# Hybrid convolution and attention block followed by top-four mixture of experts

A Trainium2 kernel in raw Bass, and a series of changes to it. Each change is traced through the code, then its result is given.

The kernel runs 256 tokens through gated convolution and attention branches, then through 32 experts with four chosen per token. Each engine has its own instruction stream. Semaphores order the streams: `bank_full` and `bank_free` count the successive uses of PSUM banks 0 to 3, and `w_hi_ready` and `w_lo_ready` count the halves of the high and low parts of the streamed dense weights. Expert weights alternate between two up buffers and two down buffers, which the sync engine refills once counts such as `up_done` and `down_done` show that the old expert's tiles are finished with them. In the expert phase bank 0 is `UP`, bank 1 `ROWS`, bank 2 `GA` and bank 3 `YB`. The PE runs one tile of 32 slots per item, and the table `cum` gives each expert's first item and the item after its last.

## The inputs

The reference program's inputs, by name, type and shape:

~~~text
x: float32 [1, 256, 1024]
norm1_g: float32 [1, 1024]
w_in: float32 [1, 1024, 4608]
b_gates: float32 [1, 2048]
conv_dw: float32 [1, 31, 512]
conv_dw_b: float32 [1, 512]
conv_ln_g: float32 [1, 512]
conv_ln_b: float32 [1, 512]
w_conv_out: float32 [1, 512, 1024]
q_norm_g: float32 [1, 64]
k_norm_g: float32 [1, 64]
w_attn_out: float32 [1, 512, 1024]
w_out: float32 [1, 1024, 1024]
norm2_g: float32 [1, 1024]
w_router: float32 [1, 1024, 32]
b_router: float32 [1, 32]
w_up_gate: float32 [1, 32, 1024, 2048]
b_up_gate: float32 [1, 32, 2048]
w_down: float32 [1, 32, 1024, 1024]
b_down: float32 [1, 32, 1024]
~~~

## The kernel

This version passes the check below. Parts that the changes do not touch are left out, as marked.

~~~python
import concourse.bass as bass
from concourse import mybir
from contextlib import ExitStack
F32 = mybir.dt.float32
F32R = mybir.dt.float32r
I32 = mybir.dt.int32
U32 = mybir.dt.uint32
ALU = mybir.AluOpType
ACT = mybir.ActivationFunctionType
AX = mybir.AxisListType
P = 128
T = 256
MT = T // P
D = 1024
KD = D // P
CC = 512
KC = CC // P
TAPS = 31
HEADS = 8
HD = 64
E = 32
TOPK = 4
FF = 1024
LIMIT = 7.0
ALPHA = 1.702
EPS = 1e-6
SLOTS = 32
REP = P // SLOTS
WIDE = 64
MAX_TILES = T // SLOTS
ITEMS = TOPK * T // SLOTS + E
T_FIRST, T_EXPERT, T_TILE, T_ORDER = 0, E + 1, E + 1 + ITEMS, E + 1 + 2 * ITEMS
T_LEAD = T_ORDER + E
TABLE = T_LEAD + 1
WIDE_FIRST, WIDE_EVERY = 7, 4
GROUPS = 9
UPS = 2
DOWNS = 1
DOWNK = KD // DOWNS
UPK = KD // UPS
FAR = 1e30
def hybrid_block(nc, x, norm1_g, w_in, b_gates, conv_dw, conv_dw_b, conv_ln_g, conv_ln_b, w_conv_out,
# ... lines 43 to 45 left out
    with ctx:
        def sb(name, shape, dt=F32):
            return ctx.enter_context(nc.sbuf_tensor(name, shape, dt))
        def sem(name):
            return ctx.enter_context(nc.semaphore(name))
        def sb_placed(name, columns):
            t = sb(name, [P, columns])
            return t, nc.sbuf_base - 4 * columns
        UP_EVEN, EVEN_AT = sb_placed("up_even", KD * 2 * FF)
        UP_ODD, ODD_AT = sb_placed("up_odd", KD * 2 * FF)
        DOWN_EVEN, DOWN_AT = sb_placed("down_even", KD * D)
        DOWN_ODD, ODD_DOWN_AT = sb_placed("down_odd", KD * D)
        up = [r[:, :].rearrange("p (k n) -> p k n", k=KD) for r in (UP_EVEN, UP_ODD)]
        down = [r[:, :].rearrange("p (k n) -> p k n", k=KD) for r in (DOWN_EVEN, DOWN_ODD)]
        REG_U, REG_E = DOWN_ODD[:, 0:2048], DOWN_ODD[:, 4096:8192]
        E_AT = ODD_DOWN_AT + 4 * 4096
        REG_H = sb("reg_h", [P, 2048])
        REG_M = sb("reg_m", [P, 1280])
        REG_R = sb("reg_r", [P, 1152])
        slots = [REG_E, DOWN_EVEN[:, 0:4096], DOWN_EVEN[:, 4096:8192]]
        def part(name, at, column, n):
            return nc.alloc_sbuf_tensor_at(name, [P, n], F32R, offset=at + 4 * column)
# ... lines 68 to 75 left out
        def tmp(at, n, **kw):
            v = UP_ODD[:, at:at + n]
            return v.rearrange("p (a b) -> p a b", **kw) if kw else v
# ... lines 79 to 98 left out
        def features(m):
            return hx[:, m, :].rearrange("t (f k) -> t k f", k=KD)
# ... lines 101 to 108 left out
        ACT_A, ACT_B, ACT_C = [REG_M[:, 256 * i:256 * i + 256] for i in range(3)]
        actT = REG_R[:, 896:1152].rearrange("p (r s) -> p r s", r=KD)
        XT = REG_R[:, 0:KD * SLOTS].rearrange("p (k s) -> p k s", k=KD)
# ... lines 112 to 159 left out
        hotT = sb("hotT", [P, MT, P], F32R)
        bgc = par[:, 0:16]
        dwb, lng, lnb = par[:, 16:20], par[:, 20:24], par[:, 24:28]
        qg, kg = par[:, 28:29], par[:, 29:30]
        bank = [ctx.enter_context(nc.psum_tensor(f"bank{i}", [P, 512], F32)) for i in range(8)]
        UP, ROWS, GA, YB = bank[0:4]
        GT = ROWS[2 * E:4 * E, T:2 * T]
        def up_columns(a, k, q):
            return up[a][:, k, :].rearrange("p (g f) -> p g f", g=2)[:, :, 256 * q:256 * q + 256]
        S_BANKS, T_BANK, O_BANK = bank[4:6], bank[6], bank[7]
        PAR_BANK, RSTD_BANK = bank[4:6]
        acc = bank[4:8]
        def sems(names):
            return [sem(n) for n in names.split()]
# ... lines 174 to 207 left out
        ATT_W, CONV_W, OUT_W = GROUPS, GROUPS + 1, GROUPS + 2
# ... lines 209 to 216 left out
        def w_parts(i):
            k = stream[i][1].shape[1]
            return [t[:, :].rearrange("p (k n) -> p k n", k=k) for t in (w_hi[i % 2], w_lo[i % 3])]
        def half_of(i, w, b):
            if i >= OUT_W:
                return w[:, b * KD // 2:(b + 1) * KD // 2, :]
            n = w.shape[2] // 2
            return w[:, :, b * n:(b + 1) * n]
        def arrived(eng, i):
            eng.wait_ge(slot_in[i % 3], 16 * (i // 3 + (1 if i % 3 else 0)))
        U_XT = 0
        U_G = U_XT + 4
        def group_use(i, b):
            b += 2 * i
            return U_G + b + (b > 15) + (b > 16)
        U_MEAN, U_VAR = U_G + 16, U_G + 18
        U_ATT = U_G + 2 * GROUPS + 2
        U_CONV = U_ATT + 4
        U_OUT = U_CONV + 4
        U_U2T = U_OUT + 4
        U_LOG = U_U2T + 4
        U_TAB = U_LOG + 1
        U_WIDE = U_TAB + 2
        U_KEYS = U_TAB + 4
        U_TURN = U_TAB + 6
        U_ENDS = U_TAB + 8
        U_ITEMS = U_TAB + 10
        SCORES = 2
        EXPS = SCORES + 1
        LAST_USE = [group_use(i, 1) for i in range(GROUPS)] + [U_ATT + 3, U_CONV + 3, U_OUT + 1, U_OUT + 3]
        def full(eng, u):
            eng.wait_ge(bank_full[u % 4], u // 4 + 1)
        def freed(eng, u):
            eng.wait_ge(bank_free[u % 4], u // 4 + 1)
        def used(eng, i):
            full(eng, LAST_USE[i])
        @block.sync
        def _(sp):
            for m in range(MT):
                sp.dma_start(hx[:, m, :], x[m * P:(m + 1) * P, :]).then_inc(x_in[m], 16)
            def up_part(a, c, n):
                return (UP_EVEN, UP_ODD)[a][:, n * c:n * c + n]
            def down_part(a, c, n):
                return (DOWN_EVEN, DOWN_ODD)[a][:, n * c:n * c + n]
            def load_up(a, c, e):
                n = 4 * FF
                sp.dma_start(up_part(a, c, n), w_up_gate[e, :, :].rearrange("(p k) n -> p (k n)", k=KD)[:, n * c:n * c + n]
                             ).then_inc(up_in[a][c // 2], 16)
            def load_up_row(a, k, e):
                n = 2 * FF
                sp.dma_start(up_part(a, k, n), w_up_gate[e, :, :].rearrange("(p k) n -> p (k n)", k=KD)[:, n * k:n * k + n]
                             ).then_inc(up_in[a][k // UPK], 16)
            def load_down(a, c, e):
                n = 2 * D
                sp.dma_start(down_part(a, c, n), w_down[e, :, :].rearrange("(p r) n -> p (r n)", r=KD)[:, n * c:n * c + n]
                             ).then_inc(down_in[a][0], 16)
            for i, (src, dst) in enumerate(stream):
                if i >= 3:
                    used(sp, i - 3)
                if i == 0:
# ... lines 277 to 280 left out
                    for r, src in ((28, q_norm_g), (29, k_norm_g)):
                        sp.dma_start(rows[r:r + 1, :].rearrange("r (h d) -> r h d", h=2),
                                     src.rearrange("(r h d) -> r h d", r=1, h=1).to_broadcast([1, 2, HD])).then_inc(par_in, 16)
                else:
                    sp.dma_start(dst, src).then_inc(slot_in[i % 3], 16)
# ... lines 286 to 290 left out
                if i == CONV_W:
                    sp.wait_ge(pv_done, HEADS)
                    load_up(1, 3, 1)
                    sp.wait_ge(cv_done, 1)
# ... lines 295 to 311 left out
            used(sp, OUT_W + 1)
            load_up_row(0, 1, 0)
            load_up(0, 2, 0)
            load_down(1, 3, 1)
            full(sp, U_LOG)
            load_down(1, 0, 1)
            def expert_of(t):
                return sp.value_load(cum[0:1, bass.ds(t + T_ORDER, 1)], min_val=0, max_val=E - 1)
            def items_before(t):
                return sp.value_load(cum[0:1, bass.ds(t + T_FIRST, 1)], min_val=1, max_val=ITEMS - 1)
            def fetch_up(a, e, items):
                n = UPK * 2 * FF
                for c in range(UPS):
                    sp.wait_ge(up_done[c], items)
                    sp.dma_start(up_part(a, c, n), w_up_gate[bass.ds(e, 1), :, :].rearrange("e (p k) n -> p (e k n)", k=KD)[:, n * c:n * c + n]
                                 ).then_inc(up_in[a][c], 16)
            def fetch_up_sooner(a, e, items):
                n = UPK // 2 * 2 * FF
                for c in range(2 * UPS):
                    sp.wait_ge(*((up_quarter, items) if c == 0 else (up_done[c // 2], items)))
                    sp.dma_start(up_part(a, c, n), w_up_gate[bass.ds(e, 1), :, :].rearrange("e (p k) n -> p (e k n)", k=KD)[:, n * c:n * c + n]
                                 ).then_inc(up_in[a][c // 2], 16)
            def fetch_down(a, e, items):
                n = DOWNK * D
                for c in range(DOWNS):
                    sp.wait_ge(down_done[c], items)
                    sp.dma_start(down_part(a, c, n), w_down[bass.ds(e, 1), :, :].rearrange("e (p r) n -> p (e r n)", r=KD)[:, n * c:n * c + n]
                                 ).then_inc(down_in[a][c], 16)
            def fetch_last_down(a, e, items):
                n = 2 * D
                sp.wait_ge(down_done[DOWNS - 1], items)
                for c in range(4):
                    sp.dma_start(down_part(a, c, n), w_down[bass.ds(e, 1), :, :].rearrange("e (p r) n -> p (e r n)", r=KD)[:, n * c:n * c + n]
                                 ).then_inc(last_in[c], 16)
            def fetch(t, a, down, up=fetch_up):
                items = items_before(t - 1)
                e = expert_of(t)
                up(a, e, items)
                down(a, e, items)
            sp.wait_ge(lead_ready, 1)
            lead = sp.value_load(cum[0:1, T_LEAD:T_LEAD + 1], min_val=1, max_val=ITEMS - 1)
            sp.wait_ge(order_ready, 1)
            third = expert_of(2)
            fetch_up_sooner(0, third, lead)
            fetch_down(0, third, lead)
            sp.wait_ge(cum_ready, 1)
            fetch(3, 1, fetch_down)
            with sp.Fori(2, E // 2 - 1) as pair:
                for a in range(2):
                    fetch(sp.snap(2 * pair + a), a, fetch_down)
            fetch(E - 2, 0, fetch_down)
            fetch(E - 1, 1, fetch_last_down)
# ... lines 364 to 368 left out
        def _(pool):
# ... lines 370 to 392 left out
            pool.wait_ge(expert_const, 2)
            nc.gpsimd.tensor_scalar(later[:], exp_col[:, 1:2], 2.0, None, ALU.is_ge).then_inc(expert_const, 1)
            nc.gpsimd.memset(steps_over[:], 1.0).then_inc(expert_const, 1)
            nc.gpsimd.memset(quarter_of[:], 0.0).then_inc(pool_step, 1)
# ... lines 397 to 408 left out
        def _(act):
            steps = [0]
            def step(ins):
                steps[0] += 1
                ins.then_inc(act_step, 1)
                act.wait_ge(act_step, steps[0])
# ... lines 415 to 426 left out
            for b in range(4):
                freed(act, U_XT + b)
            nc.scalar.activation(u_r[0], uT, ACT.Identity).then_inc(u_hi_ready, 1)
            def weights_high(i, b):
                if i == 0:
                    for c in range(4):
                        act.wait_ge(g0_in[c], 16)
                else:
                    arrived(act, i)
                nc.scalar.activation(half_of(i, w_parts(i)[0], b), half_of(i, stream[i][1], b), ACT.Identity).then_inc(w_hi_ready, 1)
            weights_high(0, 1)
            for b in range(2):
                weights_high(1, b)
            for b in range(2):
                u = U_G + b
                full(act, u)
                nc.scalar.activation(aT[:, 2 * b:2 * b + 2, :], bank[u % 4][:].rearrange("p (a b) -> p a b", a=2),
                                     ACT.Identity).then_inc(bank_free[u % 4], 1)
                weights_high(2, b)
            for b in range(2):
# ... lines 447 to 451 left out
            for i, t in enumerate((qn, kn)):
                for m in range(MT):
                    u = U_G + 4 + 2 * i + m
                    full(act, u)
                    nc.scalar.activation(t[:, m, :], bank[u % 4][:], ACT.Identity).then_inc(q_copied, 1)
                    for h in range(HEADS):
                        c = i * 16 + m * 8 + h
# ... lines 459 to 463 left out
                    weights_high(4 + i, m)
            nc.scalar.activation(rqk[:], ssqk[:], ACT.Sqrt, bias=epst[:], scale=1.0 / HD).then_inc(qk_std, 1)
            for m in range(MT):
                u = U_G + 8 + m
                full(act, u)
                nc.scalar.activation(vv[:, m, :], bank[u % 4][:], ACT.Identity).then_inc(bank_free[u % 4], 1)
                weights_high(6, m)
            def gate_bank(b, func):
                u = group_use(5, b)
                full(act, u)
                for c in range(2):
                    k = 2 * b + c
                    ins = nc.scalar.activation(gates[:, k, :], bank[u % 4][:, c * T:(c + 1) * T], func, bias=bgc[:, k:k + 1])
                ins.then_inc(bank_free[u % 4], 1)
            for i in range(16):
                if i % 2 == 1 and i < 13:
                    gate_bank((i - 1) // 2, ACT.Identity)
                if i in (2, 4, 6, 8):
                    b = i // 2 - 1
                    weights_high(7 + b // 2, b % 2)
                if i == 12:
                    for b in range(2):
                        weights_high(ATT_W, b)
                h = i - EXPS
                if 0 <= h < HEADS:
                    act.wait_ge(nmx_ready, h + 1)
                    s = sc[h % 3]
                    nc.scalar.activation(s[:, 0:P], s[:, 0:P], ACT.Exp, bias=nmx[:, h % 2, 0:1], scale=HD ** -0.5,
                                         accum_out=sm[:, h % 2, 0:1]).then_inc(exp_done, 1)
                    nc.scalar.activation(s[:, P:3 * P], s[:, P:3 * P], ACT.Exp, bias=nmx[:, h % 2, 1:2], scale=HD ** -0.5,
                                         accum_out=sm[:, h % 2, 1:2]).then_inc(exp_done, 1)
                h = i - EXPS - 1
                if 0 <= h < HEADS:
                    act.wait_ge(rsm_ready, h + 1)
                    s = sc[h % 3]
                    nc.scalar.activation(s[:, 0:P], s[:, 0:P], ACT.Identity, scale=rsm[:, h % 2, 0:1]).then_inc(p_scaled, 1)
                    nc.scalar.activation(s[:, P:3 * P], s[:, P:3 * P], ACT.Identity, scale=rsm[:, h % 2, 1:2]).then_inc(p_scaled, 1)
                h = i - EXPS - 2
                if 0 <= h < HEADS:
# ... lines 503 to 505 left out
                    nc.scalar.activation(pT[h % 2], T_BANK[:, 0:384].rearrange("p (a b) -> p a b", a=3),
                                         ACT.Identity).then_inc(t_read, 1)
                c, odd = divmod(i - EXPS - 4, 2)
                if 0 <= c < KC and not odd:
                    act.wait_ge(pv_done, 2 * c + 2)
                    nc.scalar.activation(ao_r[0][:, c, :], O_BANK[:, 0:T], ACT.Identity).then_inc(o_hi, 1)
            for b in range(6):
                freed(act, group_use(5, b))
            nc.scalar.activation(gates[:, 0:12, :], gates[:, 0:12, :], ACT.Sigmoid).then_inc(gates_ready, 1)
            full(act, U_VAR)
            nc.scalar.activation(std_c, bank[U_VAR % 4][:, 0:T], ACT.Sqrt, bias=epst[:], scale=1.0 / CC).then_inc(bank_free[U_VAR % 4], 1)
            gate_bank(6, ACT.Sigmoid)
            gate_bank(7, ACT.Sigmoid)
            weights_high(CONV_W, 0)
            act.wait_ge(norm_ready, 1)
            for c in range(KC):
                nc.scalar.activation(sq[:, c, :], xc[:, c, :], ACT.Sigmoid, bias=lnb[:, c:c + 1], scale=lng[:, c:c + 1]).then_inc(sig_ready, 1)
            for b in range(2):
                act.wait_ge(cT_ready, b + 1)
                nc.scalar.activation(cv_r[0][:, 2 * b:2 * b + 2, :], cv[:, 2 * b:2 * b + 2, :], ACT.Identity).then_inc(cv_hi, 1)
            weights_high(CONV_W, 1)
            full(act, U_ATT + 3)
            for b in range(2):
                weights_high(OUT_W, b)
            for b in range(4):
                act.wait_ge(mix_ready, b + 1)
                if b == 0:
                    full(act, LAST_USE[GROUPS - 1])
                nc.scalar.activation(u_r[0][:, 2 * b:2 * b + 2, :], mixT[:, 2 * b:2 * b + 2, :], ACT.Identity).then_inc(mix_hi, 1)
            full(act, U_CONV + 3)
            for b in range(2):
# ... lines 537 to 558 left out
            with act.Fori(0, items) as n:
                act.wait_ge(clip_ready, n + 1)
                nc.scalar.activation(ACT_B, ACT_A, ACT.Sigmoid, scale=ALPHA).then_inc(sigm_ready, 1)
                act.wait_ge(down_done[DOWNS - 1], n + 1)
                act.wait_ge(hotT_ready, n + 2)
                act.wait_ge(scattered, n + 1)
                for half in range(2):
                    r = slice(half * 64, half * 64 + 64)
                    nc.scalar.activation(ys[0:64, half, :], YB[r, :], ACT.Identity, scale=gslot[r, :]).then_inc(y_high, 1)
            for half, done in enumerate((scattered_left, scattered)):
                act.wait_ge(done, items + 1)
                nc.scalar.activation(outs[:, 0, 512 * half:512 * half + 512], acc[half][:], ACT.Identity).then_inc(out_first, 1)
                act.wait_ge(out_first, half + 1)
                act.dma_start(out[0:P, 512 * half:512 * half + 512], outs[:, 0, 512 * half:512 * half + 512]).then_inc(out_sem, 16)
        @block.vector
        def _(dve):
            steps = [0]
            def done(ins):
                steps[0] += 1
                ins.then_inc(dve_step, 1)
                return steps[0]
            def step(ins):
                dve.wait_ge(dve_step, done(ins))
            nc.vector.memset(ys[:].bitcast(F32), 0.0).then_inc(y_ready, 2)
            nc.vector.memset(hotT[:].bitcast(F32), 0.0).then_inc(hotT_ready, 1)
# ... lines 584 to 597 left out
            dve.wait_ge(u_hi_ready, 1)
            nc.vector.tensor_tensor(u_r[1], uT, u_r[0].bitcast(F32), ALU.subtract).then_inc(u_lo_ready, 1)
            def weights_low(i, b):
                hi, lo = w_parts(i)
                dve.wait_ge(w_hi_ready, 2 * i + b)
                nc.vector.tensor_tensor(half_of(i, lo, b), half_of(i, stream[i][1], b), half_of(i, hi, b).bitcast(F32),
                                        ALU.subtract).then_inc(w_lo_ready, 1)
            weights_low(0, 1)
            for b in range(2):
                weights_low(1, b)
            dve.wait_ge(par_full, 1)
            nc.vector.tensor_copy(par[:], PAR_BANK[:, 0:30]).then_inc(par_ready, 1)
            nc.vector.tensor_copy(dwT[:], PAR_BANK[:, 64:64 + KC * TAPS].rearrange("p (c w) -> p c w", c=KC)).then_inc(par_ready, 1)
            for b in range(2):
                weights_low(2, b)
            dve.wait_ge(par_ready, 2)
            dve.wait_ge(pool_const, 6)
            for b in range(2):
                for u in (U_G + b, U_G + 2 + b):
                    freed(dve, u)
                nc.vector.tensor_tensor(hp[:, 2 * b:2 * b + 2, TAPS - 1:], aT[:, 2 * b:2 * b + 2, :],
                                        sq[:, 2 * b:2 * b + 2, :], ALU.mult).then_inc(a_ready, 1)
                weights_low(3, b)
            dve.wait_ge(a_ready, 2)
            landed = [0] * KC
            def taps(first, end):
                for w in range(first, end):
                    for c in range(KC):
                        tap = hp[:, c, w:w + T]
                        if w == 0:
                            landed[c] = done(nc.vector.tensor_scalar(cv[:, c, :], tap, dwT[:, c, 0:1], dwb[:, c:c + 1], ALU.mult, ALU.add))
                        else:
                            dve.wait_ge(dve_step, landed[c])
                            ins = nc.vector.scalar_tensor_tensor(cv[:, c, :], tap, dwT[:, c, w:w + 1], cv[:, c, :], ALU.mult, ALU.add)
                            if w == TAPS - 1 and c == KC - 1:
                                ins.then_inc(cv_done, 1)
                            else:
                                landed[c] = done(ins)
            early_taps = 13
            taps(0, 5)
            weights_low(4, 0)
            taps(5, 6)
            weights_low(4, 1)
            taps(6, 10)
            for b in range(2):
# ... lines 643 to 648 left out
                v = t.rearrange("p m (h d) -> p (m h) d", d=HD)
                f = rqk[:, i * 16:i * 16 + 16].unsqueeze(2).to_broadcast([P, 16, HD])
                nc.vector.tensor_tensor(v, v, f, ALU.mult).then_inc(qk_scaled, 1)
            taps(10, 11)
            for b in range(2):
                weights_low(6, b)
            taps(11, 12)
            for j in range(4):
                i, m = divmod(j, 2)
                dve.wait_ge(qkT_full, j + 1)
                nc.vector.tensor_scalar((qT, kT)[i][:, :, m * P:(m + 1) * P], bank[4 + j][:].rearrange("p (a b) -> p a b", a=4),
                                        (qg, kg)[i], None, ALU.mult).then_inc(qkT_ready, 1)
            taps(12, early_taps)
            def attention_low(c):
                dve.wait_ge(o_hi, c + 1)
                nc.vector.tensor_tensor(ao_r[1][:, c, :], O_BANK[:, 0:T], ao_r[0][:, c, :].bitcast(F32), ALU.subtract).then_inc(o_read, 1)
            for h in range(HEADS + 1):
                if h < HEADS:
                    s = sc[h % 3]
                    slope = 2.0 ** (-8.0 * (h + 1) / HEADS)
                    dve.wait_ge(s_full, h + 1)
                    if h >= 3:
                        dve.wait_ge(t_full, h - 2)
                    nc.vector.scalar_tensor_tensor(s, dist, -slope * HD ** 0.5, S_BANKS[h % 2][:, 0:384],
                                                   ALU.mult, ALU.add).then_inc(s_read, 1)
                    dve.wait_ge(s_read, h + 1)
                    done(nc.vector.reduce_max(mx[:, h % 2, 0:1], s[:, 0:P], AX.X))
                    step(nc.vector.reduce_max(mx[:, h % 2, 1:2], s[:, P:3 * P], AX.X))
                    nc.vector.tensor_scalar(nmx[:, h % 2, :], mx[:, h % 2, :], -HD ** -0.5, None, ALU.mult).then_inc(nmx_ready, 1)
                if h >= 1:
                    g = h - 1
                    dve.wait_ge(exp_done, 2 * h)
                    if g >= 2:
                        dve.wait_ge(p_scaled, 2 * g - 2)
                    nc.vector.reciprocal(rsm[:, g % 2, :], sm[:, g % 2, :]).then_inc(rsm_ready, 1)
                if h < HEADS:
                    taps(*[early_taps + (TAPS - early_taps) * (h + i) // HEADS for i in range(2)])
                if h in (2, 3, 5, 7):
                    b = (2, 3, 5, 7).index(h)
                    weights_low(7 + b // 2, b % 2)
                if h >= 4 and h % 2 == 0:
                    attention_low((h - 4) // 2)
            full(dve, U_MEAN)
            dve.wait_ge(cv_done, 1)
            nc.vector.scalar_tensor_tensor(xc, bank[U_MEAN % 4][:, 0:T].unsqueeze(1).to_broadcast([P, KC, T]), -1.0 / CC, cv,
                                           ALU.mult, ALU.add).then_inc(bank_free[U_MEAN % 4], 1)
            freed(dve, U_MEAN)
            nc.vector.tensor_tensor(sq, xc, xc, ALU.mult).then_inc(sqr_ready, 1)
            attention_low(3)
            for b in range(2):
                weights_low(ATT_W, b)
            freed(dve, U_VAR)
            step(nc.vector.reciprocal(rstd_c, std_c))
            nc.vector.tensor_tensor(xc, xc, rstd_c.unsqueeze(1).to_broadcast([P, KC, T]), ALU.mult).then_inc(norm_ready, 1)
            dve.wait_ge(norm_ready, 1)
            for c in range(KC):
                nc.vector.tensor_scalar(cv[:, c, :], xc[:, c, :], lng[:, c:c + 1], lnb[:, c:c + 1], ALU.mult, ALU.add).then_inc(z_ready, 1)
            weights_low(CONV_W, 0)
            def conv_half(t, b):
                return t[:, 2 * b:2 * b + 2, :]
# ... lines 709 to 712 left out
            for b in range(2):
                dve.wait_ge(cT_ready, b + 1)
                dve.wait_ge(cv_hi, b + 1)
                nc.vector.tensor_tensor(conv_half(cv_r[1], b), conv_half(cv, b), conv_half(cv_r[0], b).bitcast(F32), ALU.subtract).then_inc(cv_lo, 1)
            for b in range(4):
                u = U_ATT + b
                full(dve, u)
                freed(dve, LAST_USE[GROUPS - 1])
                nc.vector.tensor_tensor(mixT[:, 2 * b:2 * b + 2, :], bank[u % 4][:].rearrange("p (a b) -> p a b", a=2),
                                        gates[:, 8 + 2 * b:10 + 2 * b, :], ALU.mult).then_inc(bank_free[u % 4], 1)
            weights_low(CONV_W, 1)
            weights_low(OUT_W, 0)
            def mix_add(b):
                u = U_CONV + b
                full(dve, u)
                if b >= 1:
                    dve.wait_ge(mix_ready, b)
                nc.vector.tensor_tensor(prod, bank[u % 4][:].rearrange("p (a b) -> p a b", a=2),
                                        gates[:, 2 * b:2 * b + 2, :], ALU.mult).then_inc(bank_free[u % 4], 1)
                freed(dve, u)
                freed(dve, U_ATT + b)
                nc.vector.tensor_tensor(mixT[:, 2 * b:2 * b + 2, :], mixT[:, 2 * b:2 * b + 2, :], prod, ALU.add).then_inc(mix_ready, 1)
            def mix_low(b):
                dve.wait_ge(mix_hi, b + 1)
                m = slice(2 * b, 2 * b + 2)
                nc.vector.tensor_tensor(u_r[1][:, m, :], mixT[:, m, :], u_r[0][:, m, :].bitcast(F32), ALU.subtract).then_inc(mix_lo, 1)
            mix_add(0)
            mix_add(1)
            mix_low(0)
            mix_add(2)
            mix_low(1)
            weights_low(OUT_W, 1)
            mix_add(3)
            mix_low(2)
            mix_low(3)
            for b in range(2):
                weights_low(OUT_W + 1, b)
            def add_to_h(n, m):
                u = U_OUT + 2 * n + m
                full(dve, u)
                hs = hx[:, m, n * 512:(n + 1) * 512]
                nc.vector.tensor_tensor(hs, hs, bank[u % 4][:], ALU.add).then_inc(bank_free[u % 4], 1)
# ... lines 755 to 768 left out
            def build_hot(slot, e):
                for m in range(MT):
                    nc.vector.tensor_scalar(hot[:, m, :], slot, pos[:, m, e], st[:, 6 + m:7 + m], ALU.is_equal, ALU.mult).then_inc(hot_built, 1)
            def build_rest(slot, e):
                for m in range(MT):
                    nc.vector.tensor_scalar(hotg[:, m, :].rearrange("p (r s) -> p r s", r=REP),
                                            slot.unsqueeze(1).to_broadcast([P, REP, SLOTS]),
                                            pos[:, m, e], None, ALU.is_equal).then_inc(rest_built, 1)
                    nc.vector.tensor_scalar(gcur[:, m:m + 1], gate[:, m, e], 1.0, None, ALU.mult).then_inc(rest_built, 1)
            def build_sel(e):
                nc.vector.tensor_scalar(sel[:], quarter_of[:], pick[:, e], None, ALU.mult).then_inc(sel_ready, 1)
            dve.wait_ge(pool_const, 14)
            build_sel(slice(0, 1))
# ... lines 782 to 788 left out
            for m in range(MT):
                last = done(nc.vector.max(top[:, m, :], lg[:, m, :]))
            dve.wait_ge(dve_step, last)
            nc.vector.tensor_scalar(st[:, 16:18], top[:, :, 0], -1.0, None, ALU.mult).then_inc(v0_ready, 1)
            for m in range(MT):
                last = done(nc.vector.max_index(topi[:, m, :], top[:, m, :], lg[:, m, :]))
            dve.wait_ge(dve_step, last)
            step(nc.vector.tensor_copy(topf[:], topi[:]))
            full_shape = [P, MT, TOPK, E]
# ... lines 798 to 826 left out
            def rows_turn(n, rows):
                dve.wait_ge(gathered, n + 1)
                nc.vector.transpose(XT, rows[:, 0:256].rearrange("p (f k) -> p k f", k=KD)).then_inc(rows_turned, 1)
            def rows_scale(n):
                dve.wait_ge(rows_turned, n + 1)
                nc.vector.tensor_tensor(XT, XT, g2c[:].unsqueeze(2).to_broadcast([P, KD, SLOTS]), ALU.mult).then_inc(xt_ready, 1)
# ... lines 833 to 850 left out
            def expert_of(n):
                return dve.value_load(cum[0:1, bass.ds(n + T_EXPERT, 1)], min_val=0, max_val=E - 1)
            def slot_of(n):
                j = dve.value_load(cum[0:1, bass.ds(n + T_TILE, 1)], min_val=0, max_val=MAX_TILES - 1)
                return iota[:, bass.ds(j * SLOTS, SLOTS)]
# ... lines 856 to 890 left out
        def _(pe):
            mm = nc.tensor.matmul
            def claim(u):
                if u >= 4:
                    freed(pe, u - 4)
            def product(o, lhs, rhs, n):
                for k in range(n):
                    ins = mm(o, lhs(k), rhs(k), start=(k == 0), stop=(k == n - 1))
                return ins
# ... lines 900 to 912 left out
            def product3(o, lhs, rhs, n, ks=None, before=None):
                for k in ks or range(n):
                    if before:
                        before(k)
                    for i, (a, b) in enumerate(((0, 0), (0, 1), (1, 0))):
                        ins = mm(o, lhs(a, k), rhs(b, k), start=(k == 0 and i == 0), stop=(k == n - 1 and i == 2))
                return ins
            def split(i, b):
                pe.wait_ge(w_lo_ready, 2 * i + b)
# ... lines 922 to 964 left out
            def out_product(i, m, first, end, before=None):
                w = w_parts(i)
                u = U_OUT + 2 * (i - OUT_W) + m
                if first == 0:
                    claim(u)
                ins = product3(bank[u % 4][:], lambda a, k: u_r[a][:, k, m * P:(m + 1) * P], lambda a, k: w[a][:, k, :], KD,
                               range(first, end), before)
                if end == KD:
                    ins.then_inc(bank_full[u % 4], 1)
                return ins
            for i in range(2, 5):
                token_group(i, U_G + 2 * i)
            def head(h):
                q0 = (h % 2) * HD
                return slice(q0, q0 + HD), h // 2
            def scores(h):
                r, c = head(h)
                if h < 2:
                    pe.wait_ge(qkT_ready, 4)
                else:
                    pe.wait_ge(s_read, h - 1)
                s = S_BANKS[h % 2]
                mm(s[:, 0:P], qT[r, c, 0:P], kT[r, c, 0:P], start=True, stop=True)
                mm(s[:, P:3 * P], qT[r, c, P:T], kT[r, c, :], start=True, stop=True).then_inc(s_full, 1)
            def transposed_probs(h):
                pe.wait_ge(p_scaled, 2 * h + 2)
                if h >= 1:
                    pe.wait_ge(t_read, h)
                for j in range(3):
                    ins = nc.tensor.transpose(T_BANK[:, j * P:(j + 1) * P], sc[h % 3][:, j * P:(j + 1) * P], ident[:])
                ins.then_inc(t_full, 1)
            def attend(h):
                r, c = head(h)
                pe.wait_ge(t_read, h + 1)
                if h % 2 == 0 and h >= 2:
                    pe.wait_ge(o_read, h // 2)
                p = pT[h % 2]
                v = [vv[:, m, h * HD:(h + 1) * HD] for m in range(MT)]
                mm(O_BANK[r, 0:P], v[0], p[:, 0, :], start=True, stop=True)
                mm(O_BANK[r, P:T], v[0], p[:, 1, :], start=True, stop=False)
                mm(O_BANK[r, P:T], v[1], p[:, 2, :], start=False, stop=True).then_inc(pv_done, 1)
            def qk_transposes():
                pe.wait_ge(qk_scaled, 2)
                for j in range(4):
                    i, m = divmod(j, 2)
                    for c in range(KC):
                        ins = nc.tensor.transpose(bank[4 + j][:, c * P:(c + 1) * P], (qn, kn)[i][:, m, c * P:(c + 1) * P], ident[:])
                    ins.then_inc(qkT_full, 1)
            def between(i):
                if i == SCORES - 1:
                    qk_transposes()
                if 0 <= i - SCORES < HEADS:
                    scores(i - SCORES)
                if 0 <= i - SCORES - 3 < HEADS:
                    transposed_probs(i - SCORES - 3)
                if i == 11:
                    pe.wait_ge(cv_done, 1)
                    claim(U_MEAN)
                    product(bank[U_MEAN % 4][:, 0:T], lambda k: ones[:], lambda k: cv[:, k, :], KC).then_inc(bank_full[U_MEAN % 4], 1)
                if i == 13:
                    pe.wait_ge(sqr_ready, 1)
                    claim(U_VAR)
                    product(bank[U_VAR % 4][:, 0:T], lambda k: ones[:], lambda k: sq[:, k, :], KC).then_inc(bank_full[U_VAR % 4], 1)
                if 0 <= i - SCORES - 4 < HEADS:
                    if i == SCORES + 4:
                        freed(pe, U_G + 8)
                        freed(pe, U_G + 9)
                    attend(i - SCORES - 4)
            for i in range(5, GROUPS):
                for b in range(2):
                    slot = 4 * (i - 5) + 2 * b
                    channel_group_bank(i, b, lambda: between(slot))
                    between(slot + 1)
            def branch(i, base, src, b, before=None):
                if b % 2 == 0:
                    split(i, b // 2)
# ... lines 1041 to 1051 left out
            for b in range(4):
                branch(CONV_W, U_CONV, cv_r, b, (lambda k: pe.wait_ge(cv_lo, k // 2 + 1)) if b == 0 else None)
            for b in range(2):
                split(OUT_W, b)
                for m in range(MT):
                    out_product(OUT_W, m, KD // 2 * b, KD // 2 * (b + 1), (lambda k: pe.wait_ge(mix_lo, k // 2 + 1)) if m == 0 else None)
            def transpose_h(m):
                freed(pe, U_OUT + m)
                freed(pe, U_OUT + 2 + m)
                for b in range(2):
                    u = U_U2T + 2 * m + b
                    claim(u)
                    for j in range(4):
                        k = 4 * b + j
                        ins = nc.tensor.transpose(bank[u % 4][:, j * P:(j + 1) * P], features(m)[:, k, :], ident[:])
                    ins.then_inc(bank_full[u % 4], 1)
            def logits(m, b):
                freed(pe, U_U2T + 2 * m + b)
                for k in range(4 * b, 4 * b + 4):
                    ins = mm(bank[U_LOG % 4][:, m * E:(m + 1) * E], u2T[:, k, m * P:(m + 1) * P], wr[:, k, :],
                             start=(k == 0), stop=(k == KD - 1))
                return ins
            split(OUT_W + 1, 0)
            out_product(OUT_W + 1, 0, 0, 4)
            out_product(OUT_W + 1, 1, 0, 4).then_inc(out_half, 1)
            split(OUT_W + 1, 1)
            out_product(OUT_W + 1, 0, 4, 8)
# ... lines 1079 to 1088 left out
            def seed(j):
                return mm(acc[j][:], ident[:], hx[:, j // 2, j % 2 * 512:(j % 2 + 1) * 512], start=True, stop=False, skip_group_check=True)
            for j in range(3):
                seed(j)
            def gather(o):
                for m in range(MT):
                    for q in range(REP):
                        ins = mm(o[q * SLOTS:(q + 1) * SLOTS, 0:256], hot[:, m, :], hx[:, m, 256 * q:256 * q + 256],
                                 start=(m == 0), stop=(m == MT - 1))
                ins.then_inc(gathered, 1)
# ... lines 1099 to 1115 left out
            def bias(n):
                pe.wait_ge(sel_ready, n + 1)
                mm(UP[:], sel[:], bup[:], start=True, stop=False, skip_group_check=True)
# ... lines 1119 to 1128 left out
            def gates_turned(m):
                for half in range(2):
                    ins = mm(GT[half * E:(half + 1) * E, m * P:(m + 1) * P], gate[:, m, :], ident[:], start=True, stop=True)
                return ins
# ... lines 1133 to 1139 left out
            gates_turned(1).then_inc(gt_full, 1)
            pe.wait_ge(order_ready, 1)
            ib = bank[U_ITEMS % 4]
            mm(ib[0:1, 0:E + 1], tiles, tri[0:E, 0:E + 1], start=True, stop=True)
            freed(pe, U_ENDS)
            mm(ib[0:1, 64:64 + ITEMS], jump, past, start=True, stop=True)
            mm(ib[0:1, 128:128 + ITEMS], tiles, past, start=True, stop=True).then_inc(bank_full[U_ITEMS % 4], 1)
            def scatter(n):
                for half, done in enumerate((scattered_left, scattered)):
                    pe.wait_ge(y_ready, 2 * n + 1 + half)
                    for m in range(MT):
                        ins = mm(acc[2 * m + half][:], hotT[:, m, :], ys[:, half, :], start=False, stop=False, skip_group_check=True)
                    ins.then_inc(done, 1)
            def up_landed(a, c, pair, first):
                if a == 1:
                    return 16 * pair + 32
                if first:
                    return 48 if c == 0 else 32
                return 16 * pair + (64 if c == 0 else 48)
            def tile(n, a, pair, first=False, last=False):
                pe.wait_ge(xt_ready, n + 1)
                for k in range(KD):
                    if k % UPK == 0:
                        pe.wait_ge(up_in[a][k // UPK], up_landed(a, k // UPK, pair, first))
                    for q in range(REP):
                        ins = mm(UP[q * SLOTS:(q + 1) * SLOTS, :], XT[:, k, :], up_columns(a, k, q),
# ... lines 1166 to 1172 left out
                pe.wait_ge(rest_built, 2 * MT * n + 2 * MT)
                for m in range(MT):
                    nc.tensor.transpose(GA[:, m * P:(m + 1) * P], hotg[:, m, :], ident[:])
                mm(GA[:, T:T + 1], hotg[:, 0, :], gcur[:, 0:1], start=True, stop=False)
                mm(GA[:, T:T + 1], hotg[:, 1, :], gcur[:, 1:2], start=False, stop=True).then_inc(hotT_full, 1)
                pe.wait_ge(hot_built, MT * n + 2 * MT)
                if first:
                    pe.wait_ge(gt_copied, 1)
                gather(ROWS)
                def next_bias():
                    pe.wait_ge(clip_ready, n + 1)
                    pe.wait_ge(lin_ready, n + 1)
                    bias(n + 1)
                if not last:
                    next_bias()
                pe.wait_ge(actT_ready, n + 1)
                if not last:
                    pe.wait_ge(down_in[a][0], 16 * pair + 64)
                for r in range(KD):
                    if last and r % 2 == 0:
                        pe.wait_ge(last_in[r // 2], 16)
                    for half in range(2):
                        row = (2 * half + r % 2) * SLOTS
                        ins = mm(YB[row:row + SLOTS, :], actT[:, r, :], down[a][:, r, half * 512:(half + 1) * 512],
                                 start=(r < 2), stop=(r >= KD - 2), skip_group_check=True)
                ins.then_inc(down_done[DOWNS - 1], 1)
                if last:
                    next_bias()
            def tiles_of(e, a, pair, last=False):
                first = pe.value_load(cum[0:1, bass.ds(e, 1)], min_val=0, max_val=ITEMS - 1)
                end = pe.value_load(cum[0:1, bass.ds(e + 1, 1)], min_val=1, max_val=ITEMS - 1)
                with pe.Fori(first, end) as n:
                    tile(n, a, pair, last=last)
            end = pe.alloc_register("first_end")
            with pe.Fori(0, end) as n:
                tile(n, 0, 0, first=True)
                pe.wait_ge(cum_ready, 1)
                pe.reg_load(end, cum[0:1, 1:2])
            tiles_of(1, 1, 0)
# ... lines 1212 to 1224 left out
_INS = ["x", "norm1_g", "w_in", "b_gates", "conv_dw", "conv_dw_b", "conv_ln_g", "conv_ln_b", "w_conv_out",
        "q_norm_g", "k_norm_g", "w_attn_out", "w_out", "norm2_g", "w_router", "b_router",
        "w_up_gate", "b_up_gate", "w_down", "b_down"]
def kernel(**inputs):
# ... lines 1229 to 1233 left out
    for name in _INS:
# ... lines 1235 to 1237 left out
        args.append(nc.dram_tensor("in_" + name, a.shape, mybir.dt.from_np(a.dtype), kind="ExternalInput").ap())
    result = nc.dram_tensor("out_0", (T, D), F32, kind="ExternalOutput").ap()
# ... lines 1240 to 1243 left out
~~~

## The check

Each version is built for the chip and then run in the instruction-level simulator with its race detector on. The run must end, and the outputs must be finite and agree with the reference within bounds. A version can fail by a data race (a PSUM bank conflict among them), a semaphore race, a deadlock, NaN or inf, wrong values, a read of memory that it has not written, or a refusal by the build. The simulator fills memory that was never written with NaN and refuses most reads of bytes that still belong to an earlier tile.

## Change 1, to the kernel above

~~~diff
--- before.py
+++ after.py
@@ -163,7 +163,7 @@
         qg, kg = par[:, 28:29], par[:, 29:30]
         bank = [ctx.enter_context(nc.psum_tensor(f"bank{i}", [P, 512], F32)) for i in range(8)]
         UP, ROWS, GA, YB = bank[0:4]
-        GT = ROWS[2 * E:4 * E, T:2 * T]
+        GT = ROWS[0:2 * E, T:2 * T]
         def up_columns(a, k, q):
             return up[a][:, k, :].rearrange("p (g f) -> p g f", g=2)[:, :, 256 * q:256 * q + 256]
         S_BANKS, T_BANK, O_BANK = bank[4:6], bank[6], bank[7]
@@ -1176,15 +1176,10 @@
                 mm(GA[:, T:T + 1], hotg[:, 0, :], gcur[:, 0:1], start=True, stop=False)
                 mm(GA[:, T:T + 1], hotg[:, 1, :], gcur[:, 1:2], start=False, stop=True).then_inc(hotT_full, 1)
                 pe.wait_ge(hot_built, MT * n + 2 * MT)
-                if first:
-                    pe.wait_ge(gt_copied, 1)
                 gather(ROWS)
-                def next_bias():
-                    pe.wait_ge(clip_ready, n + 1)
-                    pe.wait_ge(lin_ready, n + 1)
-                    bias(n + 1)
-                if not last:
-                    next_bias()
+                pe.wait_ge(clip_ready, n + 1)
+                pe.wait_ge(lin_ready, n + 1)
+                bias(n + 1)
                 pe.wait_ge(actT_ready, n + 1)
                 if not last:
                     pe.wait_ge(down_in[a][0], 16 * pair + 64)
@@ -1196,8 +1191,6 @@
                         ins = mm(YB[row:row + SLOTS, :], actT[:, r, :], down[a][:, r, half * 512:(half + 1) * 512],
                                  start=(r < 2), stop=(r >= KD - 2), skip_group_check=True)
                 ins.then_inc(down_done[DOWNS - 1], 1)
-                if last:
-                    next_bias()
             def tiles_of(e, a, pair, last=False):
                 first = pe.value_load(cum[0:1, bass.ds(e, 1)], min_val=0, max_val=ITEMS - 1)
                 end = pe.value_load(cum[0:1, bass.ds(e + 1, 1)], min_val=1, max_val=ITEMS - 1)
~~~

The change places GT on partitions 0 to 63 of ROWS, drops the first tile's wait on gt_copied before gather(ROWS), and issues bias(n + 1) ahead of the down products in every tile, the last expert's included. Two things are to be checked: whether GT has been copied out before gather writes the ROWS bank, and whether GT's new partitions hold no other live data and suit its copy.

`gather(ROWS)` writes `o[q * SLOTS:(q + 1) * SLOTS, 0:256]` for q 0 to 3, so it touches all four quadrants of bank 1. `GT` lies in the same bank at columns 256 to 511. The Trainium skill's PSUM page makes a collision a matter of bank and quadrant, not of columns. In tile 0 the printed waits ahead of the gather count `xt_ready`, `up_in`, `rest_built` and `hot_built`; none counts the copy out of `GT`. That is a fault, but the PE meets another one earlier.

`U_ENDS` is `U_TAB + 8` = 49, and 49 % 4 = 1, so its result also sits in `ROWS`. Its reader feeds `past`, which is multiplied with `tiles` and so spans the same 32 partitions as `tri[0:E, 0:E + 1]`. The PE waits for that reader at `freed(pe, U_ENDS)`, count 13. `gates_turned(1).then_inc(gt_full, 1)` is issued ahead of that wait, and the matmul between them writes only bank 3.

With `GT` at `ROWS[0:2 * E, T:2 * T]`, half 0 of that call writes partitions 0 to 31, the quadrant still being read. Nothing orders the PE write and that read.

Verdict: it fails with a data race.

Result: the version failed with a data race.

~~~text
PsumBankConflict: PSUM bank conflict (core 0): DVE READ(bank1) and the earlier PE WRITE(bank1) both use PSUM bank 1, partitions 0-31, and nothing orders them: the earlier instruction is PE instruction #1292 and engine DVE is only synchronized with PE instructions through #1291. Two engines may not access one 2048-byte PSUM bank within the same 32-partition quadrant at the same time, reads included and whether or not their bytes overlap (here partitions 0-31 on PE and 0-31 on DVE): the bank is one single-ported RAM per partition and the hardware does not arbitrate. On trn2 the NEFF runs to completion and NRT reports TRAINIUM_NC_ERROR_TYPE_PSUM_COLLISION (NRT_EXEC_COMPLETED_WITH_ERR, code 1004), a colliding read can return corrupted data and a colliding Activation or DVE write is mostly dropped; measured for every pairing of a PE write, an Activation read or write and a DVE read or write in one block, clean across quadrants and across banks. Order the two with a semaphore wait, or put them on different banks. (neuron-cc's scheduler fences such pairs, in a pass concourse does not run; Tile serializes the accesses to each PSUM bank.)
[cut]
~~~

## Change 2, to the kernel above

~~~diff
--- before.py
+++ after.py
@@ -315,6 +315,7 @@
             load_down(1, 3, 1)
             full(sp, U_LOG)
             load_down(1, 0, 1)
+            sp.wait_ge(cum_ready, 1)
             def expert_of(t):
                 return sp.value_load(cum[0:1, bass.ds(t + T_ORDER, 1)], min_val=0, max_val=E - 1)
             def items_before(t):
@@ -348,13 +349,7 @@
                 e = expert_of(t)
                 up(a, e, items)
                 down(a, e, items)
-            sp.wait_ge(lead_ready, 1)
-            lead = sp.value_load(cum[0:1, T_LEAD:T_LEAD + 1], min_val=1, max_val=ITEMS - 1)
-            sp.wait_ge(order_ready, 1)
-            third = expert_of(2)
-            fetch_up_sooner(0, third, lead)
-            fetch_down(0, third, lead)
-            sp.wait_ge(cum_ready, 1)
+            fetch(2, 0, fetch_down, fetch_up_sooner)
             fetch(3, 1, fetch_down)
             with sp.Fori(2, E // 2 - 1) as pair:
                 for a in range(2):
@@ -1179,12 +1174,9 @@
                 if first:
                     pe.wait_ge(gt_copied, 1)
                 gather(ROWS)
-                def next_bias():
-                    pe.wait_ge(clip_ready, n + 1)
-                    pe.wait_ge(lin_ready, n + 1)
-                    bias(n + 1)
-                if not last:
-                    next_bias()
+                pe.wait_ge(clip_ready, n + 1)
+                pe.wait_ge(lin_ready, n + 1)
+                bias(n + 1)
                 pe.wait_ge(actT_ready, n + 1)
                 if not last:
                     pe.wait_ge(down_in[a][0], 16 * pair + 64)
@@ -1196,8 +1188,6 @@
                         ins = mm(YB[row:row + SLOTS, :], actT[:, r, :], down[a][:, r, half * 512:(half + 1) * 512],
                                  start=(r < 2), stop=(r >= KD - 2), skip_group_check=True)
                 ins.then_inc(down_done[DOWNS - 1], 1)
-                if last:
-                    next_bias()
             def tiles_of(e, a, pair, last=False):
                 first = pe.value_load(cum[0:1, bass.ds(e, 1)], min_val=0, max_val=ITEMS - 1)
                 end = pe.value_load(cum[0:1, bass.ds(e + 1, 1)], min_val=1, max_val=ITEMS - 1)
~~~

The change makes the sync engine wait on cum_ready before fetching the third expert, now through fetch, and issues bias(n + 1) ahead of the down products in every tile. Two things are to be checked: whether cum_ready is reached without anything that the sync engine issues after that wait, and whether clip_ready, lin_ready and sel_ready reach their counts before the last expert's down products.

From `load_down(1, 0, 1)` down to the last fetch the sync engine has only the new wait, definitions and fetches, so every load of experts 0 and 1 stands above it. The PE itself stops at `pe.wait_ge(cum_ready, 1)` after its first tile, so the signal can rest on PE work through tile 0 only. That tile wants `up_in[0]` at 48 and 32 and `down_in[0][0]` at 64, all expert 0's. The third expert's tiles come behind the PE's wait and want 80, 64 and 80, which the fetch supplies with 32, 32 and 16 more. No circle forms. `items_before(1)` reads column 1, the cell that gives the PE its `end`, so buffer 0 is refilled only after expert 0's tiles. `expert_of(2)` no longer has its own wait on `order_ready`, but the PE awaits that signal ahead of the `U_ITEMS` products, whose E + 1 columns fit the `T_FIRST` part of `cum`, so `cum_ready` comes after it.

In tiles of earlier experts `clip_ready` n + 1, `lin_ready` n + 1 and `sel_ready` n + 2 are awaited before `actT_ready` and the down products, so their producers need no `down_done` of that tile. `act.Fori(0, items)` and `expert_of(n)` go by item, and the `last` flag is an argument of the PE's `tile` and `tiles_of`. `bias` writes bank 0 and the down products bank 3, so their exchange is free.

Verdict: it passes the check.

Result: the version passed the check.

## Change 3, on top of change 2

~~~diff
--- before.py
+++ after.py
@@ -315,7 +315,6 @@
             load_down(1, 3, 1)
             full(sp, U_LOG)
             load_down(1, 0, 1)
-            sp.wait_ge(cum_ready, 1)
             def expert_of(t):
                 return sp.value_load(cum[0:1, bass.ds(t + T_ORDER, 1)], min_val=0, max_val=E - 1)
             def items_before(t):
@@ -349,7 +348,13 @@
                 e = expert_of(t)
                 up(a, e, items)
                 down(a, e, items)
-            fetch(2, 0, fetch_down, fetch_up_sooner)
+            sp.wait_ge(lead_ready, 1)
+            lead = sp.value_load(cum[0:1, T_LEAD:T_LEAD + 1], min_val=1, max_val=ITEMS - 1)
+            sp.wait_ge(order_ready, 1)
+            third = expert_of(2)
+            fetch_up_sooner(0, third, lead)
+            fetch_down(0, third, lead)
+            sp.wait_ge(cum_ready, 1)
             fetch(3, 1, fetch_down)
             with sp.Fori(2, E // 2 - 1) as pair:
                 for a in range(2):
@@ -715,9 +720,13 @@
                 freed(dve, LAST_USE[GROUPS - 1])
                 nc.vector.tensor_tensor(mixT[:, 2 * b:2 * b + 2, :], bank[u % 4][:].rearrange("p (a b) -> p a b", a=2),
                                         gates[:, 8 + 2 * b:10 + 2 * b, :], ALU.mult).then_inc(bank_free[u % 4], 1)
-            weights_low(CONV_W, 1)
-            weights_low(OUT_W, 0)
-            def mix_add(b):
+            for b in range(2):
+                weights_low(OUT_W, b)
+            def mix_low(b):
+                dve.wait_ge(mix_hi, b + 1)
+                m = slice(2 * b, 2 * b + 2)
+                nc.vector.tensor_tensor(u_r[1][:, m, :], mixT[:, m, :], u_r[0][:, m, :].bitcast(F32), ALU.subtract).then_inc(mix_lo, 1)
+            for b in range(4):
                 u = U_CONV + b
                 full(dve, u)
                 if b >= 1:
@@ -727,18 +736,8 @@
                 freed(dve, u)
                 freed(dve, U_ATT + b)
                 nc.vector.tensor_tensor(mixT[:, 2 * b:2 * b + 2, :], mixT[:, 2 * b:2 * b + 2, :], prod, ALU.add).then_inc(mix_ready, 1)
-            def mix_low(b):
-                dve.wait_ge(mix_hi, b + 1)
-                m = slice(2 * b, 2 * b + 2)
-                nc.vector.tensor_tensor(u_r[1][:, m, :], mixT[:, m, :], u_r[0][:, m, :].bitcast(F32), ALU.subtract).then_inc(mix_lo, 1)
-            mix_add(0)
-            mix_add(1)
-            mix_low(0)
-            mix_add(2)
-            mix_low(1)
-            weights_low(OUT_W, 1)
-            mix_add(3)
-            mix_low(2)
+                if b >= 1:
+                    mix_low(b - 1)
             mix_low(3)
             for b in range(2):
                 weights_low(OUT_W + 1, b)
~~~

The change restores the third expert's fetch on lead_ready and order_ready, replaces weights_low(CONV_W, 1) and the split OUT_W calls with one OUT_W loop, and folds mix_add into a loop with mix_low. Two things are to be checked: whether each half of w_lo that split admits has been written and counted in w_lo_ready, and whether mix_ready and mix_hi advance in the order their waits need.

Each `weights_low(i, b)` adds 1 to `w_lo_ready`. The calls start with `weights_low(0, 1)` at 1, so 2 * i + b stands for half b of weight i, which is what `split` awaits. `CONV_W` is 10, and `weights_low(CONV_W, 0)` brings 20. The diff deletes `weights_low(CONV_W, 1)` and puts no call in its place, so 21 comes from `weights_low(OUT_W, 0)`, which writes `w_lo[2]`. `branch(CONV_W, U_CONV, cv_r, b, ...)` runs `split(i, b // 2)`: at b = 2 it awaits 21, passes, and multiplies with the upper half of `w_lo[10 % 3]`, that is `w_lo[1]`. No low part of `CONV_W` was stored in that half. The sync engine refills slot i % 3 only after `used(sp, i - 3)`, the PE's last product with the old weight, which points to `w_lo[i % 3]` lying in the slot's own bytes. Those bytes then still belong to the streamed weight's tile, and the check refuses that read; a chip would compute wrong sums.

In the new loop round b raises `mix_ready` to b + 1, and `mix_low(b - 1)` awaits `mix_hi` b, which the scalar engine gives after `mix_ready` b. That order holds. A second fault is that the count ends at 24 while `split(OUT_W + 1, 1)` awaits 25. The PE reaches that wait only after the `CONV_W` products.

Verdict: it reads memory that it has not written, or goes out of bounds.

Result: the version read memory that it had not written, or went out of bounds.

~~~text
RuntimeError: Attempt to read data for sbuf tensor w_lo1_50 (id: 14) accessed memory that's potentially conflicting with
  - down_even (line 48, 
~~~

## Change 4, on top of change 2

~~~diff
--- before.py
+++ after.py
@@ -315,7 +315,6 @@
             load_down(1, 3, 1)
             full(sp, U_LOG)
             load_down(1, 0, 1)
-            sp.wait_ge(cum_ready, 1)
             def expert_of(t):
                 return sp.value_load(cum[0:1, bass.ds(t + T_ORDER, 1)], min_val=0, max_val=E - 1)
             def items_before(t):
@@ -349,7 +348,13 @@
                 e = expert_of(t)
                 up(a, e, items)
                 down(a, e, items)
-            fetch(2, 0, fetch_down, fetch_up_sooner)
+            sp.wait_ge(lead_ready, 1)
+            lead = sp.value_load(cum[0:1, T_LEAD:T_LEAD + 1], min_val=1, max_val=ITEMS - 1)
+            sp.wait_ge(order_ready, 1)
+            third = expert_of(2)
+            fetch_up_sooner(0, third, lead)
+            fetch_down(0, third, lead)
+            sp.wait_ge(cum_ready, 1)
             fetch(3, 1, fetch_down)
             with sp.Fori(2, E // 2 - 1) as pair:
                 for a in range(2):
@@ -1171,8 +1176,6 @@
                 mm(GA[:, T:T + 1], hotg[:, 0, :], gcur[:, 0:1], start=True, stop=False)
                 mm(GA[:, T:T + 1], hotg[:, 1, :], gcur[:, 1:2], start=False, stop=True).then_inc(hotT_full, 1)
                 pe.wait_ge(hot_built, MT * n + 2 * MT)
-                if first:
-                    pe.wait_ge(gt_copied, 1)
                 gather(ROWS)
                 pe.wait_ge(clip_ready, n + 1)
                 pe.wait_ge(lin_ready, n + 1)
~~~

The change fetches the third expert after lead_ready and order_ready instead of cum_ready, and removes the first tile's wait on gt_copied before gather(ROWS). Two things are to be checked: whether the T_LEAD and T_ORDER entries of cum are written before the sync engine loads them, and whether the copy out of GT is ordered before gather writes the same bank.

`T_ORDER` is 33 + 128 = 161 and `T_LEAD` is 193. The load of column 193 stands behind `sp.wait_ge(lead_ready, 1)`, and `expert_of(2)`, column 163, behind `sp.wait_ge(order_ready, 1)`. `fetch_up_sooner(0, third, lead)` and `fetch_down(0, third, lead)` use only these two values. The sync engine first loads a `T_FIRST` column in `fetch(3, 1, fetch_down)`, after `cum_ready`. Each load follows the signal named for its entry, so this place holds.

`GT` is `ROWS[64:128, 256:512]`, in bank 1. The PE fills it in `gates_turned` and signals `gt_full`; another engine copies it out, because the PE cannot read PSUM, and `gt_copied` counts that copy. `gather(ROWS)` in tile 0 writes columns 0 to 255 of the same bank, on partitions 64 to 95 at q = 2. Its printed waits are now `xt_ready` 1, `up_in` 48 and 32, `rest_built` 4 and `hot_built` 4. They count scaled rows, weight loads and built selectors, not the copy.

The Trainium skill's PSUM page lets no two engines use one bank and quadrant at once, whatever the columns. The gather's write is unordered against the copy's read.

Verdict: it fails with a data race.

Result: the version failed with a data race.

~~~text
PsumBankConflict: PSUM bank conflict (core 0): PE WRITE(bank1) and the earlier Activation READ(bank1) both use PSUM bank 1, partitions 64-95, and nothing orders them: the earlier instruction is Activation instruction #164 and engine PE is only synchronized with Activation instructions through #163. Two engines may not access one 2048-byte PSUM bank within the same 32-partition quadrant at the same time, reads included and whether or not their bytes overlap (here partitions 64-127 on Activation and 64-95 on PE): the bank is one single-ported RAM per partition and the hardware does not arbitrate. On trn2 the NEFF runs to completion and NRT reports TRAINIUM_NC_ERROR_TYPE_PSUM_COLLISION (NRT_EXEC_COMPLETED_WITH_ERR, code 1004), a colliding read can return corrupted data and a colliding Activation or DVE write is mostly dropped; measured for every pairing of a PE write, an Activation read or write and a DVE read or write in one block, clean across quadrants and across banks. Order the two with a semaphore wait, or put them on different banks. (neuron-cc's scheduler fences such pairs, in a pass concourse does not run; Tile serializes the accesses to each PSUM bank.)
[cut]
~~~
